# A change to a kernel

A Trainium2 kernel in raw Bass for eight cores. Each change is traced through the code before it is run; then its result is given, and at the end why.

## The inputs

From the reference program:

~~~python
D_MODEL = 1024
BATCH = 8
SEQ = 4096
DEPTH = 1
CHUNK = 64
Q_BLOCK = 128
N_MEM = 256
HEAD_DIM = 64
A_HEADS = 4
A_QK_DIM = HEAD_DIM
A_V_DIM = 2 * HEAD_DIM
B_HEADS = 8
B_DIM = HEAD_DIM
B_LEFT_CHUNKS = 8
B_BAND = B_LEFT_CHUNKS + 1
REL_CLIP = 128
C_HEADS = 4
C_DIM = 128
D_FF = 2816
ROPE_THETA = 10000.0
EPS = 1e-6
NEG = -1e30
N_BRANCH = 3
A_Q = A_HEADS * 2 * A_QK_DIM
A_V = A_HEADS * A_V_DIM
B_W = B_HEADS * B_DIM
C_W = C_HEADS * C_DIM
BRANCH_W = 512
IN_COLS = 2 * A_Q + A_V + 3 * B_W + C_W
def setup_inputs(seed: int = 0) -> dict:
    key = jax.random.key(seed)
    ks = iter(jax.random.split(key, 40))
    L, D, F = DEPTH, D_MODEL, D_FF
    def w(shape, fan_in):
        return jax.random.normal(next(ks), shape, jnp.float32) * (fan_in ** -0.5)
    def gain(shape):
        return 1.0 + 0.01 * jax.random.normal(next(ks), shape, jnp.float32)
    def small(shape, s):
        return s * jax.random.normal(next(ks), shape, jnp.float32)
    return {
        "x": jax.random.normal(next(ks), (BATCH, SEQ, D), jnp.float32),
        "mem": jax.random.normal(next(ks), (BATCH, N_MEM, D), jnp.float32),
        "ffn1_norm": gain((L, D)),
        "ffn1_wg": w((L, D, F), D),
        "ffn1_wu": w((L, D, F), D),
        "ffn1_wd": w((L, F, D), F),
        "mix_norm": gain((L, D)),
        "w_in": w((L, D, IN_COLS), D),
        "a_q_norm": gain((L, A_QK_DIM)),
        "a_k_norm": gain((L, A_QK_DIM)),
        "a_lambda": small((L, 4, A_QK_DIM), 0.1),
        "a_sub_norm": gain((L, A_V_DIM)),
        "b_q_norm": gain((L, B_DIM)),
        "b_k_norm": gain((L, B_DIM)),
        "b_rel_bias": small((L, B_HEADS, 2 * REL_CLIP + 1), 0.1),
        "mem_norm": gain((L, D)),
        "w_mem_kv": w((L, D, 2 * C_W), D),
        "c_q_norm": gain((L, C_DIM)),
        "c_k_norm": gain((L, C_DIM)),
        "w_gate": w((L, D, N_BRANCH * D), D),
        "b_gate": small((L, N_BRANCH * D), 0.01),
        "w_branch": w((L, N_BRANCH, BRANCH_W, D), BRANCH_W),
        "w_out": w((L, D, D), D),
        "ffn2_norm": gain((L, D)),
        "ffn2_wg": w((L, D, F), D),
        "ffn2_wu": w((L, D, F), D),
        "ffn2_wd": w((L, F, D), F),
        "final_norm": gain((L, D)),
    }
~~~

## The kernel

This version passes the check below. Parts that the changes do not touch are left out, as marked.

~~~python
import math
from contextlib import ExitStack
import numpy as np
import concourse.bass as bass
import concourse.mybir as mybir
from concourse.bass_utils import run_bass_kernel_spmd
F32 = mybir.dt.float32
BF16 = mybir.dt.bfloat16
AF = mybir.ActivationFunctionType
ALU = mybir.AluOpType
AX = mybir.AxisListType.X
D = 1024
SEQ = 4096
NMEM = 256
DFF = 2816
NFC = DFF // 128
T = 512
EPS = 1e-6
NSLOT = 4
SLOTW = 4096
LA = 6
LAMBDA_INIT = 0.8 - 0.6 * math.exp(-0.3 * 0)
PV_FFN1, PV_MIX, PV_FFN2, PV_FIN, PV_MEMN = 0, 8, 16, 24, 32
PV_BG = 40
PV_AQ, PV_AK, PV_ASUB, PV_BQ, PV_BK, PV_CQ, PV_CK = 64, 65, 66, 67, 68, 69, 70
PV_SUBROW = 72
PV_LAM = 200
AVW = 130
BVW = 66
NPV = PV_LAM + 256
CM_INV1024, CM_BD64, CM_C128, CM_ONES, CM_IDENT, CM_ROT, CM_MASKA, CM_ONESL, CM_ONESR, CM_SEL0, CM_SEL1 = range(11)
NCM = 11
NEG = -30000.0
SM_NEGLAM, SM_GSUB, SM_EPS, SM_ONE = 0, 1, 2, 8
CSCALE = 128.0 ** -0.5
# ... lines 36 to 64 left out
UNITS, UOFF, WALLW = build_units()
# ... lines 66 to 105 left out
    def colmajor(v):
        return v.reshape(8, 128).T
# ... lines 108 to 162 left out
    def then_inc(self, sem, value=1):
        return self
    def wait_ge(self, sem, value):
        return self
    def matmul(self, *a, **k):
        return self
    def activation(self, *a, **k):
        return self
    def copy(self, *a, **k):
        return self
    def mul(self, *a, **k):
        return self
    def tensor_tensor(self, *a, **k):
        return self
    def scalar_tensor_tensor(self, *a, **k):
        return self
    def tensor_scalar(self, *a, **k):
        return self
    def tensor_copy(self, *a, **k):
        return self
    def reciprocal(self, *a, **k):
        return self
    def reduce_sum(self, *a, **k):
        return self
    def memset(self, *a, **k):
        return self
    def dma_start(self, *a, **k):
        return self
class Waits:
    def __init__(self, e):
        self.e = e
        self.seen = {}
    def wait_ge(self, name, sem, value):
        if value > self.seen.get(name, 0):
            self.seen[name] = value
            self.e.wait_ge(sem, value)
# ... lines 199 to 214 left out
    def sig(self, name, *key):
        n = self.count[name] = self.count.get(name, 0) + 1
        assert self.dry or self.value[(name, *key)] == n
        self.value[(name, *key)] = n
        return self._sem(name), 1
# ... lines 220 to 224 left out
    def at(self, name, *key):
        return name, self._sem(name), (self.value.get((name, *key), 1) if self.dry else self.value[(name, *key)])
    def vacant(self, key, bank):
        b, n = self.need[bank]
        self.bank[key] = (bank, self.tenants[bank])
        self.tenants[bank] += 1
        self.need[bank] = (bank, self.tenants[bank])
        return f"free{b}", self._sem(f"free{b}"), n
# ... lines 233 to 237 left out
    def filled(self, key):
        return self.sig(f"full{self.bank[key][0]}", key)
    def full(self, key):
        return self.at(f"full{self.bank[key][0]}", key)
    def release(self, key):
        return self._sem(f"free{self.bank[key][0]}"), 1
    def released(self, key):
        b, n = self.bank.get(key, (0, 0))
        return f"free{b}", self._sem(f"free{b}"), n + 1
class Rotation:
    def __init__(self, banks):
        self.n = 0
        self.over(banks)
    def over(self, banks):
        self.banks = list(banks)
        return self
    def take(self):
        b = self.banks[self.n % len(self.banks)]
        self.n += 1
        return b
JOBS = [(nm, 2 * g + i) for g in range(2) for nm in ("bv", "av") for i in range(2)]
JOBS += [(nm, i) for nm in ("ak", "aq", "bk", "bq", "cq") for i in range(4)]
ROPED = ("ak", "aq")
TOKEN_MAJOR = ("av", "bv")
FM = [i for i, (nm, _) in enumerate(JOBS) if nm not in TOKEN_MAJOR]
RP = [i for i, (nm, _) in enumerate(JOBS) if nm in ROPED]
JOB = {j: i for i, j in enumerate(JOBS)}
JOB_CM = {"ak": CM_BD64, "aq": CM_BD64, "bk": CM_BD64, "bq": CM_BD64, "cq": CM_C128}
JOB_PV = {"ak": PV_AK, "aq": PV_AQ, "bk": PV_BK, "bq": PV_BQ, "cq": PV_CQ}
def build_program(S=SEQ, debug=False):
    NT = S // T
    NKB = S // 128
    nc = bass.Bass("TRN2", target_bir_lowering=False)
    xT = nc.dram_tensor("xT", [D, S], F32, kind="ExternalInput").ap()
    memT = nc.dram_tensor("memT", [D, NMEM], F32, kind="ExternalInput").ap()
    wall = nc.dram_tensor("wall", [128, WALLW], F32, kind="ExternalInput").ap()
    pvec_d = nc.dram_tensor("pvec", [128, NPV], F32, kind="ExternalInput").ap()
    cmat_d = nc.dram_tensor("cmat", [128, NCM * 128], F32, kind="ExternalInput").ap()
    cos_d = nc.dram_tensor("cosT", [128, S], F32, kind="ExternalInput").ap()
    sin_d = nc.dram_tensor("sinT", [128, S], F32, kind="ExternalInput").ap()
    btab_d = nc.dram_tensor("btab", [128, 8, 640], F32, kind="ExternalInput").ap()
    outT = nc.dram_tensor("outT", [D, S], F32, kind="ExternalOutput").ap()
    scr = nc.dram_tensor("scr", [128, WALLW], BF16, kind="Internal").ap()
    es = ExitStack()
    def sb(name, shape, dt):
        return es.enter_context(nc.sbuf_tensor(name, shape, dt))
    akT = sb("akT", [128, 4, S], BF16)
    avc = sb("avc", [128, NKB, 4, AVW], BF16)
    bkT = sb("bkT", [128, 4, 1024], BF16)
    bvc = sb("bvc", [128, 8, 8, BVW], BF16)
    x_sb = sb("x_sb", [128, 8, T], F32)
    hT = sb("hT", [128, 8, T], BF16)
    U = sb("U", [128, 24, T], BF16)
    wring = sb("wring", [128, NSLOT, SLOTW], BF16)
    cos_sb = sb("cos_sb", [128, T], F32)
    sin_sb = sb("sin_sb", [128, T], F32)
    BT = sb("BT", [128, 8, 640], BF16)
    mkT = sb("mkT", [128, 4, NMEM], BF16)
    mvc = sb("mvc", [128, 2, 4, AVW], BF16)
    cm = sb("cm", [128, NCM, 128], BF16)
    pv = sb("pv", [128, PV_LAM], F32)
    sm = sb("sm", [128, 16], F32)
    smb = sb("smb", [128, 24], F32)
    asm = sb("asm", [128, 48], F32)
    sqh = sb("sqh", [128, 2, T], BF16)
    ftmp = sb("ftmp", [128, 6, T], F32)
    etmp = sb("etmp", [128, 6, T], BF16)
    qn = sb("qn", [128, 2, T], BF16)
    psall = es.enter_context(nc.psum_tensor("psall", [128, 8, 512], F32))
    ps = [psall[:, i, :] for i in range(8)]
    def hid(fc):
        return U[:, fc, :]
    def C(i, m=128):
        return cm[:, i, 0:m]
    def aqT(h):
        return U[:, h, :]
    def bqT(c):
        return U[:, 4 + c, :]
    def cqT(h):
        return U[:, 8 + h, :]
    def oT(n, k):
        return U[:, 12 + 4 * n + k, :]
    def yT(k):
        return U[:, k, :]
    lamv = ftmp[:, 1, 0:256]
    ERING, BLAG = 7, 3
    def a_exp(n, comp):
        k = 2 * (n % ERING) + comp
        return etmp[:, k, :] if k < 6 else U[:, 10 + k, :]
    def b_exp(n):
        k = n % ERING
        return etmp[:, 2 * k:2 * k + 2, :] if k < 3 else U[:, 2 * k - 6:2 * k - 4, :] if k < 5 else U[:, 2 * k + 10:2 * k + 12, :]
    def a_weighted(t):
        nkb = 4 * t + 4
        plan, done = [], 0
        for n in range(4 * nkb):
            now = []
            if done % nkb == 0 and done > 0 and n - done < 4:
                plan.append(now)
                continue
            if n - done >= 2:
                now.append(done)
                done += 1
                if n - done >= 2 and done % nkb and n % 2 == 0:
                    now.append(done)
                    done += 1
            plan.append(now)
        plan[-1] += range(done, 4 * nkb)
        return plan
    Uf = U[:, 8:24, :].bitcast(F32).rearrange("p (k a) c -> p k (a c)", a=2)
    xflat = x_sb[:, :, :].rearrange("p a b -> p (a b)")
    rn = ftmp[:, 5, :]
    eps_ap = sm[:, SM_EPS:SM_EPS + 1]
    oraw = ftmp[:, 0:3, :].rearrange("p a b -> p (a b)")[:, 0:1032].rearrange("p (a c) -> p a c", c=129)
    odiff = ftmp[:, 5, :].rearrange("p (a c) -> p a c", c=128)
    osqr = oraw[:, 0:4, 0:128]
    onorm = sqh[:, 0, :].rearrange("p (a c) -> p a c", c=128)
    brec = [asm[:, 16 + 8 * k:24 + 8 * k].rearrange("p (a b) -> p a b", a=2) for k in range(2)]
    crec = [asm[:, 32 + 4 * k:36 + 4 * k].rearrange("p (a b) -> p a b", a=2) for k in range(2)]
    gsub_row = pv[:, PV_SUBROW:PV_SUBROW + 128]
    etf = etmp[:, :, :].rearrange("p (a b) c -> p a (b c)", b=2).bitcast(F32)
    one_ap = sm[:, SM_ONE:SM_ONE + 1]
    def gain(col):
        return pv[:, col:col + 1]
    def xnext(kc):
        return ftmp[:, 3 + kc, :] if kc < 2 else etf[:, kc - 2, :] if kc < 5 else ftmp[:, kc - 5, :]
    def xnext_sq(kc):
        return (qn, sqh)[kc % 4 // 2][:, kc % 2, :]
    def job_dst(t, nm, i):
        if nm == "ak":
            return akT[:, i, t * T:(t + 1) * T]
        if nm == "aq":
            return aqT(i)
        if nm == "bk":
            return bkT[:, i, (t % 2) * T:(t % 2) * T + T]
        if nm == "bq":
            return bqT(i)
        if nm == "cq":
            return cqT(i)
        if nm == "av":
            return avc[:, t * 4 + i, :, 0:128]
        return bvc[:, (t * 4 + i) % 8, :, 0:64]
    per_tile = [f"ffn1_up{i}" for i in range(11)] + [f"ffn1_dn{dc}" for dc in range(8)]
    per_tile += ["in_bv", "in_av", "in_ak", "in_aq", "in_bk", "in_bq", "in_cq"]
    for dc in range(8):
        per_tile.append(f"gate{dc}")
        if dc % 2 == 0:
            per_tile.append(f"br{dc // 2}")
    per_tile += ["wo0", "wo1"]
    per_tile += [f"ffn2_up{i}" for i in range(11)] + [f"ffn2_dn{dc}" for dc in range(8)]
    UIDX = {nm: k for k, (nm, w) in enumerate(UNITS)}
    UOFF["mem"] = (0, 2 * 8 * NMEM)
    stream = []
    for t in range(NT):
        for nm in per_tile:
            if t == 0 and nm == "ffn1_dn3":
                stream.append((t, "mem"))
            if t == 0 and nm == "in_bv":
                stream += [(t, "mk"), (t, "mv")]
            stream.append((t, nm))
    place = {u: i for i, u in enumerate(stream)}
    unit_end = {}
    def home(nm):
        return UIDX[nm] % 5
    def is_cast(i):
        t, nm = stream[i]
        return nm != "mem" and (nm in ("mk", "mv") or t <= home(nm))
    def is_kept(i):
        t, nm = stream[i]
        return nm not in ("mem", "mk", "mv") and t == home(nm) and t + 1 < NT
    i_mem = place[0, "mem"]
    memx = wring[:, i_mem % NSLOT, :].bitcast(F32).rearrange("p (k s) -> p k s", k=8)
    memh = etmp[:, 0:4, :].rearrange("p a (b s) -> p (a b) s", b=2)
    memsq = [w[:, :, :].rearrange("p a (b s) -> p (a b) s", b=2) for w in (qn, sqh)]
    V = Values()
    sig, dsig, at = V.sig, V.dsig, V.at
    vacant, beside, filled, full, release, released = V.vacant, V.beside, V.filled, V.full, V.release, V.released
    NORM_GAIN = (PV_FFN1, PV_MIX, PV_FFN2, PV_FIN)
    def b_blocks(t):
        return list(range(max(0, 4 * t - 4), 4 * t + 4))
# ... lines 418 to 420 left out
    def b_order(t):
        return [(cc, j) for cc in range(4) for j in b_blocks(t)]
    def half(hf):
        return slice(256 * hf, 256 * hf + 256)
# ... lines 425 to 428 left out
    WO_GROUPS = [(dc, hf) for hf in range(2) for dc in range(8)]
    def bank_of(key):
        return ps[V.bank[key][0]]
    def tick(tails):
        for g in list(tails):
            if next(g, "end") == "end":
                tails.remove(g)
    def landed(i):
        return at(("cast" if is_cast(i) else "w") + str(i % NSLOT), i)
# ... lines 438 to 443 left out
    def pe_program(e):
# ... lines 445 to 452 left out
        def Wv(i, off, n):
            return wring[:, i % NSLOT, off:off + n]
# ... lines 455 to 488 left out
        def memory():
            nb = Rotation(range(6))
            i, iv = unit("mk"), unit("mv")
            for step in range(6):
                if step < 4:
                    key = ("mk", step)
                    q.wait_ge(*vacant(key, b := nb.take()))
                    for kc in range(8):
                        q.wait_ge(*at("mh", kc))
                        mm = e.matmul(ps[b][:, 0:NMEM], Wv(i, (step * 8 + kc) * 128, 128), memh[:, kc, :],
                                      start=(kc == 0), stop=(kc == 7))
                    mm.then_inc(*filled(key))
                else:
                    key = ("mv", step - 4)
                    q.wait_ge(*vacant(key, b := nb.take()))
                    for kc in range(8):
                        mm = e.matmul(ps[b][:, :], memh[:, kc, (step - 4) * 128:(step - 3) * 128], Wv(iv, kc * 512, 512),
                                      start=(kc == 0), stop=(kc == 7))
                    mm.then_inc(*filled(key))
                if step >= 2:
                    h = step - 2
                    key = ("mkst", h)
                    q.wait_ge(*vacant(key, b := nb.take()))
                    q.wait_ge(*at("mksq", h))
                    e.matmul(ps[b][:, 0:NMEM], C(CM_C128), sqh[:, h % 2, 0:NMEM], start=True, stop=True).then_inc(*filled(key))
            unit_end[i] = ("mk", 3)
            unit_end[iv] = ("mv", 1)
        def ffn(t, f):
            nb = Rotation(range(7))
            first = 0
            if f == 2:
                slots = [unit("ffn2_up0"), unit("ffn2_up1")]
                banks = [nb.take() for _ in range(6)]
                for hf in range(2):
                    for fc in range(3):
# ... lines 524 to 539 left out
            for fc in range(first, NFC):
                if fc % 2 == 0:
                    i = unit(f"ffn{f}_up{fc // 2}")
                for part in range(2):
                    key = ("gu"[part], t, f, fc)
                    q.wait_ge(*vacant(key, b := nb.take()))
                    for kc in range(8):
                        if f == 1:
# ... lines 548 to 552 left out
                if f == 1 and fc == 0 and t > 0:
                    q.wait_ge(*at("xsq", t - 1, 3, 7))
                    stat_mm(t - 1, 3, 7, U[:, 23, :])
            nb.over(range(5 if t == 0 and f == 1 else 6))
            slots, before = {}, None
            for dc, hf in down_groups(f):
# ... lines 559 to 564 left out
                cols = slice(0, T) if hf is None else half(hf)
                q.wait_ge(*vacant(key, b := nb.take()))
                for fc in range(NFC):
                    q.wait_ge(*released(("u", t, f, fc)))
# ... lines 569 to 589 left out
        def projections(t):
            nb = Rotation(range(8))
            slot = {}
            for step in range(len(JOBS) + 2):
                if step < len(JOBS):
                    nm, ci = JOBS[step]
                    if ci == 0:
                        slot[nm] = unit(f"in_{nm}")
                    i = slot[nm]
                    key = ("pj", t, step)
                    q.wait_ge(*vacant(key, b := nb.take()))
                    for kc in range(8):
                        q.wait_ge(*at("h", t, 1, kc, int(nm not in TOKEN_MAJOR or ci >= 2)))
                        if nm in TOKEN_MAJOR:
                            mm = e.matmul(ps[b][:, :], hT[:, kc, ci * 128:(ci + 1) * 128], Wv(i, kc * 512, 512),
                                          start=(kc == 0), stop=(kc == 7))
                        else:
                            mm = e.matmul(ps[b][:, :], Wv(i, (ci * 8 + kc) * 128, 128), hT[:, kc, :],
                                          start=(kc == 0), stop=(kc == 7))
                    mm.then_inc(*filled(key))
                    unit_end[i] = key
                if step == 0 and t > 0:
                    stat_group(t, 1, 7, 1)
                if step - 1 in FM:
                    key = ("hs", t, step - 1)
                    q.wait_ge(*vacant(key, b := nb.take()))
                    q.wait_ge(*at("hsq", t, step - 1))
                    e.matmul(ps[b][:, :], C(JOB_CM[JOBS[step - 1][0]]), sqh[:, FM.index(step - 1) % 2, :],
                             start=True, stop=True).then_inc(*filled(key))
                if step - 2 in RP:
                    key = ("rt", t, step - 2)
                    q.wait_ge(*vacant(key, b := nb.take()))
                    q.wait_ge(*released(("pj", t, step - 2)))
                    e.matmul(ps[b][:, :], C(CM_ROT), qn[:, RP.index(step - 2) % 2, :],
                             start=True, stop=True).then_inc(*filled(key))
        def a_tail(t, h, nb):
            for _ in range(11 if h < 3 else 13):
                yield
            key = ("otr", t, h)
            q.wait_ge(*vacant(key, b := nb.take()))
            q.wait_ge(*at("onorm", t, h))
            for qb in range(4):
                mm = e.matmul(ps[b][:, qb * 128:qb * 128 + 128], onorm[:, qb, :], C(CM_IDENT), start=(qb == 0),
                              stop=(qb == 3), skip_group_check=True)
            mm.then_inc(*filled(key))
            yield
        def attention_a(t, tails, nb):
            nkb = 4 * t + 4
            order = [(h, j) for h in range(4) for j in range(nkb)]
            q.wait_ge(*at("vones"))
            def weighted(n):
                h, j = order[n]
                qb0 = max(j - 4 * t, 0)
                if j == 0:
                    q.wait_ge(*vacant(("ao", t, h, 0), 0))
                    q.wait_ge(*beside(("ao", t, h, 0), 1))
                    q.wait_ge(*vacant(("ao", t, h, 1), 2))
                if j >= 4 * t:
                    q.wait_ge(*released(("pj", t, JOB["av", j - 4 * t])))
                for comp in range(2):
                    E = a_exp(n, comp)
                    q.wait_ge(*released(("aS", t, h, j, comp)))
                    for qb in range(qb0, 4):
                        g = 4 * comp + qb
                        mm = e.matmul(ps[g // 3][:, (g % 3) * 129:(g % 3) * 129 + 129], E[:, qb * 128:qb * 128 + 128],
                                      avc[:, j, h, 0:129], start=(j == 0 and g % 3 == 0), stop=(j == nkb - 1),
                                      skip_group_check=True)
                mm.then_inc(*sig("apv", t, h, j))
            plan = a_weighted(t)
            for n, (h, j) in enumerate(order):
                q.wait_ge(*at("rope", t, JOB["aq", h]))
                q.wait_ge(*at("rope", t, JOB["ak", h]))
                c0 = max(j - 4 * t, 0) * 128
                diag = j >= 4 * t
                bs = []
                for comp in range(2):
                    q.wait_ge(*vacant(("aS", t, h, j, comp), b := nb.take()))
                    bs.append(b)
                for comp in range(2):
                    rows = slice(comp * 64, comp * 64 + 64)
                    mm = e.matmul(ps[bs[comp]][:, c0:T], akT[rows, h, j * 128:(j + 1) * 128], aqT(h)[rows, c0:T],
                                  start=True, stop=not diag, skip_group_check=True)
                    if diag:
                        mm = e.matmul(ps[bs[comp]][:, c0:c0 + 128], C(CM_IDENT), C(CM_MASKA), start=False,
                                      stop=True, skip_group_check=True)
                    mm.then_inc(*filled(("aS", t, h, j, comp)))
                for w in plan[n]:
                    weighted(w)
                tick(tails)
                if j == nkb - 1:
                    while tails:
                        tick(tails)
                    g = a_tail(t, h, nb if h < 3 else Rotation((3,)))
                    next(g)
                    tails.append(g)
        def turn(key, bank, src, ready):
            q.wait_ge(*ready)
            q.wait_ge(*vacant(key, bank))
            for qb in range(4):
                mm = e.matmul(ps[bank][:, qb * 128:qb * 128 + 128], src[:, qb * 128:qb * 128 + 128], C(CM_IDENT),
                              start=(qb == 0), stop=(qb == 3), skip_group_check=True)
            mm.then_inc(*filled(key))
        def b_tail(t, cc):
            for _ in range(10):
                yield
            turn(("btr", t, cc), (cc % 2) * 2, qn[:, cc % 2, :], released(("bO", t, cc)))
            yield
        def attention_b(t, tails):
            nb = Rotation((4, 6))
            order = b_order(t)
            q.wait_ge(*at("bones"))
            def weighted(n):
                cc, j = order[n]
                qlo, qhi, _, _ = b_cols(t, j)
                bo = (cc % 2) * 2
                if j == order[0][1]:
                    q.wait_ge(*vacant(("bO", t, cc), bo))
                    q.wait_ge(*beside(("bO", t, cc), bo + 1))
                q.wait_ge(*released(("pj", t, JOB["bv", 3])))
                q.wait_ge(*at("bE", t, cc, j))
                for half in range(2):
                    for qb in range(qlo, qhi + 1):
                        o = (qb - 4 * t) * 65
                        mm = e.matmul(ps[bo + half][:, o:o + 65], b_exp(n)[:, half, (qb - qlo) * 128:(qb - qlo) * 128 + 128],
                                      bvc[:, j % 8, 2 * cc + half, 0:65], start=(j == order[0][1] and qb == qlo),
                                      stop=(j == order[-1][1]), skip_group_check=True)
                mm.then_inc(*sig("bpv", t, cc, j))
            for n, (cc, j) in enumerate(order):
                _, _, c0, c1 = b_cols(t, j)
                key = ("bS", t, cc, j)
                q.wait_ge(*released(("pj", t, JOB["bq", cc])))
                q.wait_ge(*released(("pj", t, JOB["bk", cc])))
                q.wait_ge(*vacant(key, b := nb.take()))
                q.wait_ge(*beside(key, b + 1))
                for half in range(2):
                    rows = slice(half * 64, half * 64 + 64)
                    mm = e.matmul(ps[b + half][:, 0:c1 - c0], bkT[rows, cc, (j % 8) * 128:(j % 8 + 1) * 128],
                                  bqT(cc)[rows, c0:c1], start=True, stop=True)
                mm.then_inc(*filled(key))
                tick(tails)
                tick(tails)
                if cc == 0 and j == order[-1][1]:
                    while tails:
                        tick(tails)
                if n >= BLAG:
                    weighted(n - BLAG)
                if j == order[-1][1]:
                    g = b_tail(t, cc)
                    next(g)
                    tails.append(g)
            for n in range(len(order) - BLAG, len(order)):
                weighted(n)
        def attention_c(t, tails):
            nb = Rotation((4, 5, 6, 7))
            q.wait_ge(*at("mones"))
            q.wait_ge(*released(("mv", 1)))
            for step in range(6):
                if step < 4:
                    h = step
                    q.wait_ge(*released(("pj", t, JOB["cq", h])))
                    q.wait_ge(*released(("mk", h)))
                    for mb in range(2):
                        key = ("cS", t, h, mb)
                        q.wait_ge(*vacant(key, b := nb.take()))
                        e.matmul(ps[b][:, :], mkT[:, h, mb * 128:(mb + 1) * 128], cqT(h),
                                 start=True, stop=True).then_inc(*filled(key))
                if step == 0:
                    while tails:
                        tick(tails)
                if 1 <= step < 5:
                    h = step - 1
                    bo = (h % 2) * 2
                    q.wait_ge(*vacant(("cO", t, h), bo))
                    q.wait_ge(*beside(("cO", t, h), bo + 1))
                    for mb in range(2):
                        q.wait_ge(*released(("cS", t, h, mb)))
                        for qb in range(4):
                            mm = e.matmul(ps[bo + qb // 2][:, (qb % 2) * 129:(qb % 2) * 129 + 129],
                                          etmp[:, (2 * h + mb) % 6, qb * 128:qb * 128 + 128], mvc[:, mb, h, 0:129],
                                          start=(mb == 0 and qb % 2 == 0), stop=(mb == 1), skip_group_check=True)
                        mm.then_inc(*sig("cpv", t, h, mb))
                if step >= 2:
                    h = step - 2
                    turn(("ctr", t, h), (h % 2) * 2, qn[:, h % 2, :], released(("cO", t, h)))
        def gates(t):
            nb = Rotation(range(7))
            for dc in range(8):
                i = unit(f"gate{dc}")
                if dc % 2 == 0:
                    ib = unit(f"br{dc // 2}")
                for n in range(3):
                    key = ("pg", t, dc, n)
                    q.wait_ge(*vacant(key, b := nb.take()))
                    for kc in range(8):
                        mm = e.matmul(ps[b][:, :], Wv(i, (n * 8 + kc) * 128, 128), hT[:, kc, :],
                                      start=(kc == 0), stop=(kc == 7))
                    mm.then_inc(*filled(key))
                unit_end[i] = key
                for n in range(3):
                    key = ("pb", t, dc, n)
                    q.wait_ge(*vacant(key, b := nb.take()))
                    for kc in range(4):
                        if n == 0:
                            q.wait_ge(*released(("otr", t, kc)))
                        else:
                            q.wait_ge(*released((("btr", "ctr")[n - 1], t, kc)))
                        mm = e.matmul(ps[b][:, :], Wv(ib, (((dc % 2) * 3 + n) * 4 + kc) * 128, 128), oT(n, kc),
                                      start=(kc == 0), stop=(kc == 3))
                    mm.then_inc(*filled(key))
                unit_end[ib] = key
            nb.over(range(6))
            slots, before = [unit("wo0"), unit("wo1")], None
            for dc, hf in WO_GROUPS:
                key = ("po", t, dc, hf)
                q.wait_ge(*vacant(key, b := nb.take()))
                for kc in range(8):
                    q.wait_ge(*at("y", t, kc))
                    mm = e.matmul(ps[b][:, half(hf)], Wv(slots[dc // 4], ((dc % 4) * 8 + kc) * 128, 128),
                                  yT(kc)[:, half(hf)], start=(kc == 0), stop=(kc == 7))
                mm.then_inc(*filled(key))
                unit_end[slots[dc // 4]] = key
                if before is not None:
                    stat_group(t, 2, *before)
                before = (dc, hf)
        q.wait_ge(*at("cm"))
        for t in range(NT):
            if t == 0:
                for kc in range(8):
                    q.wait_ge(*at("x0sq" + "ad"[kc % 2], t, kc))
                    stat_mm(t, 0, kc, U[:, kc, :])
            ffn(t, 1)
            if t == 0:
                memory()
            projections(t)
            tails, nb = [], Rotation((3, 4, 5, 6, 7))
            attention_a(t, tails, nb)
            attention_b(t, tails)
            attention_c(t, tails)
            gates(t)
            ffn(t, 2)
    def act_program(e):
        q = Waits(e)
        def setup():
            q.wait_ge(*at("lamsum", 1))
            e.activation(out=sm[:, 6:8], in_=sm[:, 4:6], func=AF.Exp).then_inc(*sig("lamexp"))
        def rstd(out, p, key, name, *event):
            e.activation(out=out, in_=p, func=AF.Ln, bias=eps_ap, scale=1.0).then_inc(*release(key))
            q.wait_ge(*released(key))
            e.activation(out=out, in_=out, func=AF.Exp, scale=-0.5).then_inc(*sig(name, *event))
        def memory_norm():
            q.wait_ge(*full(("ms",)))
            rstd(rn[:, 0:NMEM], bank_of(("ms",))[:, 0:NMEM], ("ms",), "mr")
        def memory_square():
            q.wait_ge(*landed(i_mem))
            for g in range(2):
                e.activation(out=memsq[g], in_=memx[:, 4 * g:4 * g + 4, :],
                             func=AF.Square, scale=1.0).then_inc(*sig("msq", g))
        def memory():
            for step in range(5):
                if step < 4:
                    h = step
                    q.wait_ge(*full(("mk", h)))
                    if h >= 2:
                        q.wait_ge(*full(("mkst", h - 2)))
                    e.activation(out=sqh[:, h % 2, 0:NMEM], in_=bank_of(("mk", h))[:, 0:NMEM], func=AF.Square,
                                 scale=1.0).then_inc(*sig("mksq", h))
                if step >= 1:
                    h = step - 1
                    q.wait_ge(*full(("mkst", h)))
                    if h >= 2:
                        q.wait_ge(*released(("mk", h - 2)))
                    rstd(ftmp[:, h % 2, 0:NMEM], bank_of(("mkst", h))[:, 0:NMEM], ("mkst", h), "mkr", h)
            for mb in range(2):
                q.wait_ge(*full(("mv", mb)))
                e.copy(out=mvc[:, mb, :, 0:128],
                       in_=bank_of(("mv", mb))[:, :].rearrange("p (a c) -> p a c", c=128)).then_inc(*release(("mv", mb)))
        def x_square(t, n, dc, key):
            q.wait_ge(*released(key))
            if n == 1 and dc >= 2:
                q.wait_ge(*at("statmm", t, n, dc - 2, 1))
            elif dc >= 2:
                q.wait_ge(*at("statmm", t, n, dc - 2))
            e.activation(out=U[:, 22 + dc % 2, :], in_=x_sb[:, dc, :], func=AF.Square,
                         scale=1.0).then_inc(*sig("xsq", t, n, dc))
        def x_square_half(t, n, dc, hf, key):
            q.wait_ge(*released(key))
            if dc >= 2:
                q.wait_ge(*at("statmm", t, n, dc - 2, hf))
            e.activation(out=U[:, 22 + dc % 2, half(hf)], in_=x_sb[:, dc, half(hf)], func=AF.Square,
                         scale=1.0).then_inc(*sig("xsq", t, n, dc, hf))
        def norm_half(t, n, hf):
            key = ("st", t, n, hf)
            q.wait_ge(*full(key))
            if n == 2:
                q.wait_ge(*at("h", t, 1, 7, 1))
            elif t > 0:
                q.wait_ge(*at("h", t - 1, 3, 7))
            else:
                q.wait_ge(*at("h", t, 0, 7))
            rstd(rn[:, half(hf)], bank_of(key)[:, 0:256], key, "r", t, n, hf)
        def norm(t, n):
            key = ("st", t, n)
            q.wait_ge(*full(key))
# ... lines 893 to 943 left out
        def projections(t):
            for step in range(len(JOBS) + 1):
                if step < len(JOBS):
                    nm, ci = JOBS[step]
                    key = ("pj", t, step)
                    q.wait_ge(*full(key))
                    if nm == "av":
                        e.copy(out=job_dst(t, nm, ci),
                               in_=bank_of(key)[:, :].rearrange("p (a c) -> p a c", c=128)).then_inc(*release(key))
                    elif nm == "bv":
                        e.copy(out=job_dst(t, nm, ci),
                               in_=bank_of(key)[:, :].rearrange("p (a c) -> p a c", c=64)).then_inc(*release(key))
                    else:
                        m = FM.index(step)
                        if m >= 2:
                            q.wait_ge(*full(("hs", t, FM[m - 2])))
                        e.activation(out=sqh[:, m % 2, :], in_=bank_of(key)[:, :], func=AF.Square,
                                     scale=1.0).then_inc(*sig("hsq", t, step))
                if step - 1 in FM:
                    m = FM.index(step - 1)
                    q.wait_ge(*full(("hs", t, step - 1)))
                    if m >= 2:
                        q.wait_ge(*released(("pj", t, FM[m - 2])))
                    rstd(ftmp[:, m % 2, :], bank_of(("hs", t, step - 1))[:, :], ("hs", t, step - 1), "hr", t, step - 1)
        def a_tail(t, h):
            for _ in range(8 if h < 3 else 5):
                yield
            q.wait_ge(*at("oss", t, h))
            e.activation(out=asm[:, 12:16], in_=asm[:, 8:12], func=AF.Ln, bias=eps_ap,
                         scale=1.0 / 128).then_inc(*sig("oln", t, h))
            q.wait_ge(*at("oln", t, h))
            e.activation(out=asm[:, 12:16], in_=asm[:, 12:16], func=AF.Exp, scale=-0.5).then_inc(*sig("or", t, h))
            yield
        def attention_a(t, tails):
            nkb = 4 * t + 4
            for h in range(4):
                for j in range(nkb):
                    c0 = max(j - 4 * t, 0) * 128
                    if h * nkb + j >= ERING:
                        ph, pj = divmod(h * nkb + j - ERING, nkb)
                        q.wait_ge(*at("apv", t, ph, pj))
                    for comp in range(2):
                        key = ("aS", t, h, j, comp)
                        q.wait_ge(*full(key))
                        e.activation(out=a_exp(h * nkb + j, comp)[:, c0:T], in_=bank_of(key)[:, c0:T],
                                     func=AF.Exp, scale=0.125).then_inc(*release(key))
                    tick(tails)
                    if t == 0 and h >= 2:
                        hb = 4 * h - 8 + j
                        q.wait_ge(*at("btmask", 1))
                        bexp = e.activation(out=BT[:, hb, :], in_=BT[:, hb, :], func=AF.Exp, scale=1.0)
                        if hb == 7:
                            bexp.then_inc(*sig("btexp"))
                while tails:
                    tick(tails)
                g = a_tail(t, h)
                next(g)
                tails.append(g)
        def attention_b(t, tails):
            order = b_order(t)
            for n, (cc, j) in enumerate(order):
                _, _, c0, c1 = b_cols(t, j)
                key = ("bS", t, cc, j)
                if n >= ERING:
                    q.wait_ge(*at("bpv", t, *order[n - ERING]))
                q.wait_ge(*full(("bS", t, cc, j)))
                b = V.bank[key][0]
                e.activation(out=b_exp(n)[:, :, 0:c1 - c0], in_=psall[:, b:b + 2, 0:c1 - c0], func=AF.Exp,
                             scale=0.125).then_inc(*release(key))
                tick(tails)
                tick(tails)
                if cc == 0 and j == order[-1][1]:
                    while tails:
                        tick(tails)
        def attention_c(t):
            for h in range(4):
                for mb in range(2):
                    key = ("cS", t, h, mb)
                    if h == 3:
                        q.wait_ge(*at("cpv", t, 0, mb))
                    q.wait_ge(*full(key))
                    e.activation(out=etmp[:, (2 * h + mb) % 6, :], in_=bank_of(key)[:, :], func=AF.Exp,
                                 scale=CSCALE).then_inc(*release(key))
        def gates(t):
            for dc in range(8):
                for n in range(3):
                    key = ("pg", t, dc, n)
                    gf = ftmp[:, n, :]
                    q.wait_ge(*full(key))
                    e.activation(out=gf, in_=bank_of(key)[:, :], func=AF.Exp, bias=smb[:, dc * 3 + n:dc * 3 + n + 1],
                                 scale=-1.0).then_inc(*release(key))
                    q.wait_ge(*released(key))
                    e.activation(out=gf, in_=gf, func=AF.Ln, bias=one_ap, scale=1.0).then_inc(*sig("gate2", t, dc, n))
                    if dc >= 2:
                        q.wait_ge(*at("y", t, dc - 2))
                    q.wait_ge(*at("gate2", t, dc, n))
                    e.activation(out=etmp[:, (dc * 3 + n) % 6, :], in_=gf, func=AF.Exp,
                                 scale=-1.0).then_inc(*sig("gate3", t, dc, n))
            for dc, hf in WO_GROUPS:
                x_square_half(t, 2, dc, hf, ("po", t, dc, hf))
                if dc == 7:
                    norm_half(t, 2, hf)
        setup()
        for t in range(NT):
# ... lines 1048 to 1057 left out
            tails = []
            attention_a(t, tails)
            attention_b(t, tails)
            attention_c(t)
            gates(t)
            ffn(t, 2)
    def dve_program(e):
# ... lines 1065 to 1097 left out
        def memory():
            for h in range(4):
                q.wait_ge(*at("mkr", h))
                e.scalar_tensor_tensor(out=mkT[:, h, :], in0=bank_of(("mk", h))[:, 0:NMEM], scalar=gain(PV_CK),
                                       in1=ftmp[:, h % 2, 0:NMEM], op0=ALU.mult,
                                       op1=ALU.mult).then_inc(*release(("mk", h)))
# ... lines 1104 to 1113 left out
                dst = hT[:, kc, :] if n < 3 else Uf[:, kc, :]
                src = xnext(kc) if n == 0 and t > 0 else x_sb[:, kc, :]
                e.scalar_tensor_tensor(out=dst, in0=src, scalar=gain(NORM_GAIN[n] + kc), in1=rn,
                                       op0=ALU.mult, op1=ALU.mult).then_inc(*sig("h", t, n, kc))
        def ffn(t, f):
            for fc in range(NFC):
                sg = ftmp[:, fc % 3, :]
                kg, ku = ("g", t, f, fc), ("u", t, f, fc)
                q.wait_ge(*at("sig3", t, f, fc))
                e.tensor_tensor(out=sg, in0=sg, in1=bank_of(kg)[:, :], op=ALU.mult).then_inc(*release(kg))
                q.wait_ge(*full(ku))
                q.wait_ge(*released(kg))
                if f == 1 and fc in (8, 16) and t > 0:
                    q.wait_ge(*at(f"st{fc // 16}", t - 1))
                e.tensor_tensor(out=hid(fc), in0=sg, in1=bank_of(ku)[:, :], op=ALU.mult).then_inc(*release(ku))
                if f == 1 and t > 0 and 1 <= fc <= 3:
                    norm(t - 1, 3, range(8)[3 * fc - 3:3 * fc])
            for dc, hf in down_groups(f):
                key = ("dn", t, f, dc) if hf is None else ("dn", t, f, dc, hf)
                cols = slice(0, T) if hf is None else half(hf)
                q.wait_ge(*full(key))
                if f == 1 and t > 0:
                    q.wait_ge(*at(f"xl{dc // 4}", t))
                e.scalar_tensor_tensor(out=x_sb[:, dc, cols], in0=bank_of(key)[:, cols], scalar=0.5, in1=x_sb[:, dc, cols],
                                       op0=ALU.mult, op1=ALU.add).then_inc(*release(key))
                if t == 0 and (dc, hf) == (5, 0):
                    memory_norm()
                if hf == 1:
                    for kc in range(8)[4 * dc - 20:4 * dc - 16]:
                        norm_half(t, 1, 0, [kc])
                if f == 2 and t + 1 < NT and 3 <= dc <= 5:
                    norm(t + 1, 0, range(8)[3 * dc - 9:3 * dc - 6])
            if f == 1:
                norm_half(t, 1, 1)
            elif t + 1 == NT:
                norm(t, 3)
        def projections(t):
            for step in range(len(JOBS) + 2):
                if step - 1 in FM:
                    nm, ci = JOBS[step - 1]
                    m = FM.index(step - 1)
                    key = ("pj", t, step - 1)
                    dst = job_dst(t, nm, ci)
                    if nm in ROPED:
                        k = RP.index(step - 1)
                        dst = qn[:, k % 2, :]
                        if k >= 2:
                            q.wait_ge(*full(("rt", t, RP[k - 2])))
                            q.wait_ge(*at("t1", t, RP[k - 2]))
                    q.wait_ge(*at("hr", t, step - 1))
                    e.scalar_tensor_tensor(out=dst, in0=bank_of(key)[:, :], scalar=gain(JOB_PV[nm]),
                                           in1=ftmp[:, m % 2, :], op0=ALU.mult, op1=ALU.mult).then_inc(*release(key))
                if step - 2 in RP:
                    i = step - 2
                    nm, ci = JOBS[i]
                    t1, t2 = ftmp[:, 2 + RP.index(i) % 2, :], ftmp[:, 4, :]
                    key = ("rt", t, i)
                    q.wait_ge(*at("sin", t))
                    q.wait_ge(*full(key))
                    if RP.index(i) >= 1:
                        q.wait_ge(*at("rope", t, RP[RP.index(i) - 1]))
                    e.tensor_tensor(out=t2, in0=bank_of(key)[:, :], in1=sin_sb[:, :], op=ALU.mult).then_inc(*release(key))
                    q.wait_ge(*at("t1", t, i))
                    q.wait_ge(*released(key))
                    e.tensor_tensor(out=job_dst(t, nm, ci), in0=t1, in1=t2, op=ALU.add).then_inc(*sig("rope", t, i))
        def a_tail(t, h):
            q.wait_ge(*at("apv", t, h, 4 * t + 3))
            e.tensor_copy(out=oraw[:, 0:6, :].rearrange("p (a b) c -> p a (b c)", a=2),
                          in_=psall[:, 0:2, 0:387]).then_inc(*release(("ao", t, h, 0)))
            e.tensor_copy(out=oraw[:, 6:8, :].rearrange("p b c -> p (b c)"),
                          in_=ps[2][:, 0:258]).then_inc(*release(("ao", t, h, 1)))
            for x in range(2):
                q.wait_ge(*released(("ao", t, h, x)))
            if h == 3:
                yield
            e.reciprocal(out=asm[:, 0:8], in_=oraw[:, :, 128]).then_inc(*sig("orec", t, h))
            q.wait_ge(*at("orec", t, h))
            e.tensor_scalar(out=asm[:, 4:8], in0=asm[:, 4:8], scalar1=sm[:, SM_NEGLAM:SM_NEGLAM + 1], scalar2=None,
                            op0=ALU.mult).then_inc(*sig("olam", t, h))
            q.wait_ge(*at("olam", t, h))
            e.tensor_tensor(out=oraw[:, :, 0:128], in0=oraw[:, :, 0:128],
                            in1=asm[:, 0:8].unsqueeze(2).to_broadcast([128, 8, 128]), op=ALU.mult).then_inc(*sig("osc", t, h))
            if h == 3:
                yield
            q.wait_ge(*at("osc", t, h))
            e.tensor_tensor(out=odiff, in0=oraw[:, 0:4, 0:128], in1=oraw[:, 4:8, 0:128],
                            op=ALU.add).then_inc(*sig("od", t, h))
            if h == 3:
                yield
            q.wait_ge(*at("od", t, h))
            e.tensor_tensor(out=osqr, in0=odiff, in1=odiff, op=ALU.mult).then_inc(*sig("osq", t, h))
            q.wait_ge(*at("osq", t, h))
            e.reduce_sum(out=asm[:, 8:12], in_=osqr, axis=AX).then_inc(*sig("oss", t, h))
            for _ in range(9 if h < 3 else 4):
                yield
            q.wait_ge(*at("or", t, h))
            for qb in range(4):
                if qb == 2 and h == 3:
                    yield
                mm = e.scalar_tensor_tensor(out=onorm[:, qb, :], in0=odiff[:, qb, :], scalar=asm[:, 12 + qb:13 + qb],
                                            in1=gsub_row, op0=ALU.mult, op1=ALU.mult)
            mm.then_inc(*sig("onorm", t, h))
            yield
            yield
            yield
            key = ("otr", t, h)
            q.wait_ge(*full(key))
            e.tensor_copy(out=oT(0, h), in_=bank_of(key)[:, :]).then_inc(*release(key))
            yield
        def attention_a(t, tails):
            for h in range(4):
                for j in range(4 * t + 4):
                    tick(tails)
                while tails:
                    tick(tails)
                if t == 0 and h == 0:
                    mask_bias()
                g = a_tail(t, h)
                next(g)
                tails.append(g)
        def b_tail(t, cc):
            for _ in range(4):
                yield
            key = ("bO", t, cc)
            bo = V.bank[key][0]
            q.wait_ge(*at("bpv", t, cc, 4 * t + 3))
            pair = psall[:, bo:bo + 2, 0:260].rearrange("p h (a c) -> p h a c", c=65)
            rec = brec[cc % 2]
            e.reciprocal(out=rec, in_=pair[:, :, :, 64]).then_inc(*sig("brec", t, cc))
            q.wait_ge(*at("brec", t, cc))
            if cc >= 2:
                q.wait_ge(*full(("btr", t, cc - 2)))
            e.tensor_tensor(out=qn[:, cc % 2, :].rearrange("p (a h c) -> p h a c", a=4, h=2), in0=pair[:, :, :, 0:64],
                            in1=rec.unsqueeze(3).to_broadcast([128, 2, 4, 64]), op=ALU.mult).then_inc(*release(key))
            yield
            yield
            yield
            yield
            yield
            key = ("btr", t, cc)
            q.wait_ge(*full(key))
            e.tensor_copy(out=oT(1, cc), in_=bank_of(key)[:, :]).then_inc(*release(key))
            yield
        def attention_b(t, tails):
            order = b_order(t)
            q.wait_ge(*at("btexp"))
            for n, (cc, j) in enumerate(order):
                qlo, qhi, c0, c1 = b_cols(t, j)
                E = b_exp(n)[:, :, 0:c1 - c0]
                q.wait_ge(*released(("bS", t, cc, j)))
                e.tensor_tensor(out=E, in0=E, in1=BT[:, 2 * cc:2 * cc + 2, (qlo - j) * 128:(qhi - j + 1) * 128],
                                op=ALU.mult).then_inc(*sig("bE", t, cc, j))
                tick(tails)
                tick(tails)
                if j == order[-1][1]:
                    while cc == 0 and tails:
                        tick(tails)
                    g = b_tail(t, cc)
                    next(g)
                    tails.append(g)
        def attention_c(t, tails):
            while tails:
                tick(tails)
            for step in range(6):
                if 1 <= step < 5:
                    h = step - 1
                    key = ("cO", t, h)
                    bo = V.bank[key][0]
                    q.wait_ge(*at("cpv", t, h, 1))
                    pair = psall[:, bo:bo + 2, 0:258].rearrange("p g (a c) -> p g a c", c=129)
                    rec = crec[h % 2]
                    e.reciprocal(out=rec, in_=pair[:, :, :, 128]).then_inc(*sig("crec", t, h))
                    q.wait_ge(*at("crec", t, h))
                    q.wait_ge(*full(("ctr", t, h - 2) if h >= 2 else ("btr", t, 2 + h)))
                    e.tensor_tensor(out=qn[:, h % 2, :].rearrange("p (g a c) -> p g a c", g=2, a=2),
                                    in0=pair[:, :, :, 0:128], in1=rec.unsqueeze(3).to_broadcast([128, 2, 2, 128]),
                                    op=ALU.mult).then_inc(*release(key))
                if step >= 2:
                    key = ("ctr", t, step - 2)
                    q.wait_ge(*full(key))
                    e.tensor_copy(out=oT(2, step - 2), in_=bank_of(key)[:, :]).then_inc(*release(key))
        def gates(t):
            fa, fb = ftmp[:, 3, :], ftmp[:, 4, :]
            for dc in range(8):
                for n in range(3):
                    key = ("pb", t, dc, n)
                    q.wait_ge(*at("gate3", t, dc, n))
                    q.wait_ge(*full(key))
                    if n == 0 and dc >= 1:
                        q.wait_ge(*at("y", t, dc - 1))
                    if n == 2:
                        q.wait_ge(*at("ysum", t, dc))
                    e.tensor_tensor(out=(fa, fb, fb)[n], in0=etmp[:, (dc * 3 + n) % 6, :], in1=bank_of(key)[:, :],
                                    op=ALU.mult).then_inc(*release(key))
                    if n == 1:
                        q.wait_ge(*released(("pb", t, dc, 0)))
                        q.wait_ge(*released(key))
                        e.tensor_tensor(out=fa, in0=fa, in1=fb, op=ALU.add).then_inc(*sig("ysum", t, dc))
                q.wait_ge(*released(key))
                e.tensor_tensor(out=yT(dc), in0=fa, in1=fb, op=ALU.add).then_inc(*sig("y", t, dc))
            for dc, hf in WO_GROUPS:
                key = ("po", t, dc, hf)
                q.wait_ge(*full(key))
                e.tensor_tensor(out=x_sb[:, dc, half(hf)], in0=bank_of(key)[:, half(hf)], in1=x_sb[:, dc, half(hf)],
                                op=ALU.add).then_inc(*release(key))
                if hf == 1 and dc >= 2:
                    norm_half(t, 2, 0, [dc - 2])
            norm_half(t, 2, 0, [6, 7])
            norm_half(t, 2, 1)
        setup()
        for t in range(NT):
# ... lines 1325 to 1334 left out
            tails = []
            attention_a(t, tails)
            attention_b(t, tails)
            attention_c(t, tails)
            gates(t)
# ... lines 1340 to 1438 left out
    for name in V.names:
        V.sem[name] = es.enter_context(nc.semaphore(f"s_{name}"))
    block = es.enter_context(nc.Block())
    @block.tensor
    def _(e):
        pe_program(e)
    @block.scalar
    def _(e):
        act_program(e)
    @block.vector
    def _(e):
        dve_program(e)
    @block.gpsimd
    def _(e):
        pool_program(e)
    @block.sync
    def _(e):
        sp_program(e)
    es.close()
    return nc
def make_core_inputs(inputs, b, S=SEQ, shared=None):
# ... lines 1460 to 1465 left out
def make_shared(inputs, S=SEQ):
# ... lines 1467 to 1476 left out
def kernel(**inputs):
    x = np.asarray(inputs["x"])
    B, S, _ = x.shape
# ... lines 1480 to 1488 left out
~~~

## The check

Each version is built for the chip and then run in the instruction-level simulator with its race detector on. The run must end, and the outputs must be finite and agree with the reference within bounds. A version can fail by a data race, a semaphore race, a deadlock, NaN or inf, wrong values, a read of memory that it has not written, or a refusal by the build. The simulator fills memory that was never written with NaN and refuses most reads of bytes that still belong to an earlier tile.

## Change 1, to the kernel above

~~~diff
--- before.py
+++ after.py
@@ -342,7 +342,7 @@
                     now.append(done)
                     done += 1
             plan.append(now)
-        plan[-1] += range(done, 4 * nkb)
+        plan[-1] += range(done, 4 * nkb - 2)
         return plan
     Uf = U[:, 8:24, :].bitcast(F32).rearrange("p (k a) c -> p k (a c)", a=2)
     xflat = x_sb[:, :, :].rearrange("p a b -> p (a b)")
@@ -682,6 +682,7 @@
                     g = a_tail(t, h, nb if h < 3 else Rotation((3,)))
                     next(g)
                     tails.append(g)
+            return weighted, len(order) - 2
         def turn(key, bank, src, ready):
             q.wait_ge(*ready)
             q.wait_ge(*vacant(key, bank))
@@ -694,7 +695,7 @@
                 yield
             turn(("btr", t, cc), (cc % 2) * 2, qn[:, cc % 2, :], released(("bO", t, cc)))
             yield
-        def attention_b(t, tails):
+        def attention_b(t, tails, a_weighted_step, a_last):
             nb = Rotation((4, 6))
             order = b_order(t)
             q.wait_ge(*at("bones"))
@@ -726,6 +727,8 @@
                     mm = e.matmul(ps[b + half][:, 0:c1 - c0], bkT[rows, cc, (j % 8) * 128:(j % 8 + 1) * 128],
                                   bqT(cc)[rows, c0:c1], start=True, stop=True)
                 mm.then_inc(*filled(key))
+                if n < 2:
+                    a_weighted_step(a_last + n)
                 tick(tails)
                 tick(tails)
                 if cc == 0 and j == order[-1][1]:
@@ -822,8 +825,8 @@
                 memory()
             projections(t)
             tails, nb = [], Rotation((3, 4, 5, 6, 7))
-            attention_a(t, tails, nb)
-            attention_b(t, tails)
+            last = attention_a(t, tails, nb)
+            attention_b(t, tails, *last)
             attention_c(t, tails)
             gates(t)
             ffn(t, 2)
@@ -1177,6 +1180,8 @@
                     q.wait_ge(*released(key))
                     e.tensor_tensor(out=job_dst(t, nm, ci), in0=t1, in1=t2, op=ALU.add).then_inc(*sig("rope", t, i))
         def a_tail(t, h):
+            if h == 3:
+                yield
             q.wait_ge(*at("apv", t, h, 4 * t + 3))
             e.tensor_copy(out=oraw[:, 0:6, :].rearrange("p (a b) c -> p a (b c)", a=2),
                           in_=psall[:, 0:2, 0:387]).then_inc(*release(("ao", t, h, 0)))
~~~

### Trace

1. The diff, hunk by hunk.
   - `a_weighted`: `plan[-1] += range(done, 4 * nkb - 2)` drops the last two value steps of branch A from the plan (head 3, `j = nkb-2, nkb-1`).
   - PE `attention_a` now returns `weighted, len(order) - 2`.
   - PE `attention_b` takes these two names.
   - After `mm.then_inc(*filled(key))` of `bS`, `if n < 2: a_weighted_step(a_last + n)` issues the two steps. They touch PSUM banks 0 to 2, the `a_exp` ring (`etmp`, `U[16..23]`) and semaphore `apv`.
   - The caller passes `*last`.
   - DVE `a_tail` gets one `yield` for h == 3 before its `apv` wait.
   - ACT is untouched.

2. Plan at t = 0, nkb = 4, 16 steps. n=2 gives 0, n=3 gives 1, n=4 gives 2, n=5 gives 3. n=6 and 7 are skipped (`n - done < 4`). n=8 gives 4 and 5, n=9 gives 6, n=10 gives 7, n=11 is skipped. n=12 gives 8 and 9, n=13 gives 10, n=14 gives 11, and n=15 is skipped with done = 12. The last entry becomes `range(12, 14)`, so steps 12 and 13 run in `attention_a`, and 14 and 15 run in `attention_b`. Could the plan already hold 14 for some t, making it run twice? An append needs `n - done >= 2`, so at n = 4nkb-1 the largest step appended is 4nkb-3. Each step is issued exactly once, in the old order, so the `apv` counts agree.

3. Arguments: `weighted` is a closure over attention_a's `order` and `q`, and `a_last = 16t + 14`. `b_order(t)` has at least 16 entries, so n = 0 and 1 both occur. The accumulation group in banks 0 to 2 begins at `j == 0`, which stays in `attention_a`. The intervening `bS` matmuls go to banks 4/5 and 6/7, so their starts do not clear the written bits of banks 0 to 2.

4. Does the postponed `apv` create a cycle? DVE `a_tail(3)` yields at its `next`. DVE `attention_b` n = 0 waits for `released(bS 0)`, and the first tick then waits for `apv(3, 4t+3)`. PE issues that after `bS` n = 1, which needs banks 6 and 7 freed by ACT's A exponentials. None of that needs DVE's tail.
   ACT's `a_tail(3)` has five yields before its `oss` wait: one at `next`, four in the ticks of n = 0 and 1. At n = 2, after that exponential, it waits for `oss`. DVE reaches `oss` in its second tick of n = 1: tick one does the copies, two the reciprocal and scale, three `od`, four `osq` and `oss`. That needs `released(bS 1)`, which ACT has already produced. PE's later `otr` waits for `onorm`, which follows ACT's `or`. At n = 3 for t = 0 PE drains its tails before `weighted(0)`, and DVE needs only `bS 3`, already issued. No cycle is found.

5. Do banks 0 and 1 remain safe for `bO`? `q.wait_ge(*vacant(("bO", t, cc), bo))` runs at n = BLAG = 3, after both moved steps. The `ao` release by DVE comes after its `apv` wait. `beside` is left out, but its arguments are unchanged and its call order relative to the `ao` calls is too.

6. Now the buffers that the moved steps read. `a_exp(n, comp)` uses k = 2·(n % 7) + comp, in `etmp` for k < 6. `b_exp(n)` uses slot n % 7, with `etmp[2k:2k+2]` for k < 3. Formerly every A step preceded the first `bS` matmul on PE. MATMULs complete in program order, as the Trainium skill's TensorE page states, so `full(bS 0)` implied that all A reads were over. After the change `full(bS 0)` is raised before `weighted(16t+14)`, and `full(bS 1)` before `weighted(16t+15)`.
   Which B exponential can then write a slot that a moved step still reads? The slots of the moved steps are 2t % 7 and (2t+1) % 7.

7. t = 0: step 14 has slot 0, so `etmp[0]` and `etmp[1]`. `b_exp(0)` is `etmp[0:2]`, the same bytes. Step 14 is h = 3, j = 2, `qb0` = 2, and reads `E[:, 256:512]` of both planes. ACT's write for n = 0 is `out=b_exp(n)[:, :, 0:c1 - c0]`. `b_cols` is left out, but its extent is bounded by printed lines: `B_LEFT_CHUNKS = 8` with 64-row chunks means key block 0 reaches query blocks 0 to 4. At t = 0 the tile holds query blocks 0 to 3, all of which attend to block 0. Their scores must be computed in that step, so the width is 512. Columns 256 to 511 overlap.

8. Is there a wait that closes this? ACT's waits before the write are `bpv` only for `n >= ERING`, then `full(("bS", t, cc, j))`. The last A wait on ACT is in `attention_a`: step 15 waits for `apv` of step 8. ACT's `while tails` drains the h = 2 tail, whose `oss` depends on steps up to 11. `btmask` concerns `BT`. ACT's h = 3 tail waits for `oss`, which does follow `apv` 15, but only at n = 2, after the n = 0 write. On PE, `weighted(14)` waits for `released(aS 14)`, which orders it behind ACT's producing exponential and not ahead of ACT's next overwrite. Nothing orders PE's read of `etmp[0:2]` against ACT's write for B n = 0. The suspicion follows through: a write-after-read conflict on SBUF.

9. Remaining slots. t = 0, step 15, slot 1 against B n = 1: the read is j = 3, columns 384 to 511. B n = 1 is j = 1, query blocks 1 to 3, written columns 0 to 383, so they do not overlap. t = 1: slots 2 and 3; B n = 2 uses slot 2, but `bS 2` is issued after both moved steps, so `full(bS 2)` covers it. t = 3: step 63 has slot 0, read columns 384 to 511; B n = 0 is key block 8, reaching only query block 12, columns 0 to 127, disjoint. t = 4: step 78 has slot 1 and precedes `bS 1`, ordered. t = 7: step 126 has slot 0, columns 256 to 511, against columns 0 to 127, disjoint. `b_exp(3)` on `U[0:2]` comes later and does not meet the moved steps.

10. Weighing. No deadlock or semaphore miscount was found, and operand shapes are unchanged. In the first tile, ACT's exponential for (cc 0, j 0) and PE's value matmuls for A head 3, block 2 touch `etmp[0:2]`, columns 256 to 511, with no ordering. If ACT were early the values would also be wrong, but the missing order exists on every schedule, so the race detector should be first to object. The forecast is a data race. The residual doubt is that `b_cols` is unseen and its width is derived.

Verdict before the run: it fails with a data race (chance of passing: 7 in 100).

### Result

The version failed with a data race.

~~~text
RaceCondition: Single-core race (core 0)
WRITE(etmp) without proper synchronization with prior op READ(etmp) which is PE instruction #1083, but this WRITE is only synchronized with PE instructions through #1082.
Prior Instruction I-1407 :  PE Matmult out=[dt.float32@psall_set+258:[[4096, 128], [1, 129]]] in=[dt.bfloat16@avc_set+1430:[[16640, 128], [1, 129]], dt.bfloat16@etmp_set+256:[[3072, 128], [1, 128]]] start_tensor_calc=False stop_tensor_calc=False tile_size=(128, 128) tile_position=(0, 0) 
Current Instruction I-28930 : ACT Activation out=[dt.bfloat16@etmp_set:[[3072, 128], [1, 1024]]] in=[dt.float32@psall_set+2048:[[4096, 128], [1, 1024]], 0, 0.125, 0] func=ActivationFunctionType.Exp  update:S[s_free4]++1
~~~

## Trying a fix

Steps 7 and 8 found it: PE #1083, reading etmp_set+256, is the first value matmul of A step 14; #1082 ends bS 0. ACT I-28930 writes 1024 columns of the same slot. ACT must wait for the moved step's apv wherever the ring slots coincide.

~~~diff
--- before.py
+++ after.py
@@ -1010,4 +1010,7 @@
                 if n >= ERING:
                     q.wait_ge(*at("bpv", t, *order[n - ERING]))
+                for ja in (4 * t + 2, 4 * t + 3):
+                    if (12 * t + 12 + ja) % ERING == n:
+                        q.wait_ge(*at("apv", t, 3, ja))
                 q.wait_ge(*full(("bS", t, cc, j)))
                 b = V.bank[key][0]
~~~

ACT now overwrites slot 0 only after apv of step 14, and likewise in other tiles whose slots coincide. PE reaches both moved steps needing only the A exponentials and banks 4 to 7 that ACT freed earlier, never a B exponential, so no cycle appears. The apv counts are unchanged and only PE raises them. DVE's in-place product follows ACT's release. A second race behind the first, or a deadlock in left-out lines, is the remaining risk. Chance of passing: 89 in 100.

The patched version passed the check.

The run confirms that the added waits close the race without a deadlock; the patched version was not run on a chip. It cures the fault with more order than needed: by the trace's column readings, which rest on `b_cols`, those at n = 1 in tile 0 and in tiles 3 and 7 guard disjoint bytes. "banks 4 to 7 that ACT freed earlier" is false: DVE freed bank 7 in tile 0.

## Why change 1 failed

The rule, that engines are ordered only through semaphores and unsynced access is a real hazard, is the Trainium skill's architecture page. Before the change every value step preceded the first `bS` on PE, so `full(("bS", t, cc, j))` covered the reads as well. A chip has the same missing order and may read overwritten weights. Whether timing would hide it is not run.

The trace in hindsight. The forecast was right. One detail of step 4 is false: in tile 0 the last tenant of bank 7 before B is head 2's `otr` (take 34 of `nb`, counted from 0, and 34 % 5 = 4 is bank 7), so DVE's head 2 copy frees that bank and not an A exponential of ACT. DVE drains the head 2 tail before it starts the head 3 tail, so the finding of no cycle stands. Steps 6 to 8 decided it and hold. Step 7 rested on the left-out `b_cols`; the message settles that width, both planes being written in full. Step 9 also rested on `b_cols` for its disjoint columns, and it passed over tiles 2, 5 and 6 and steps 62, 79 and 127; their slots (4 and 5, 3 and 4, 5 and 6, slot 6, slot 2, and slot 1 with columns 384 to 511) give no further clash under the same reading. The patched version orders the coinciding slots whatever the columns, so its pass does not test that reading. It keeps the postponed `apv`, so the deadlock doubt of step 4 and the bank doubt of step 5 are settled for the simulator.

To carry over. When reads are moved behind an instruction whose completion semaphore another engine uses as its only licence to overwrite, recompute which ring slots both sides hold at the seam between the two phases, tile by tile.
